# A change to a kernel

A Trainium2 kernel in Tile for eight cores. Each change is traced through the code before it is run; then its result is given, and at the end why.

## The inputs

From the reference program:

~~~python
D_MODEL = 1024
BATCH = 1
SEQ = 256
DEPTH = 2
GRID_W = 64
CTX_LEN = 256
N_EVEN = (DEPTH + 1) // 2
N_ODD = DEPTH // 2
MLA_HEADS = 8
MLA_NOPE = 64
MLA_ROPE = 32
MLA_V = 64
Q_LORA = 256
KV_LORA = 128
Q_BLOCK = 128
POOL_WINDOWS = (2, 4, 8, 16)
POOL_GROUP = 128
POOL_WIDTH = POOL_GROUP * len(POOL_WINDOWS)
RET_HEADS = 8
RET_DK = 128
RET_DV = 256
RET_CHUNK = 128
RET_QK_W = RET_HEADS * RET_DK
RET_V_W = RET_HEADS * RET_DV
D_FF = 4 * D_MODEL
ROPE_BASE = 10000.0
EPS = 1e-6
EVEN_IN = Q_LORA + KV_LORA + MLA_ROPE + POOL_WIDTH
EVEN_MIX = MLA_HEADS * MLA_V + POOL_WIDTH
ODD_IN = 2 * RET_QK_W + 2 * RET_V_W
ODD_MIX = RET_V_W
kernel_name = 'hybrid_mla_pool_retention_dit'
_drawn_inputs = setup_float32
def setup_float32(seed: int = 0) -> dict:
    key = jax.random.key(0)
    keys = jax.random.split(key, 22)
    def nrm(i, shape, scale=1.0):
        return jax.random.normal(keys[i], shape, jnp.float32) * scale
    def gain(i, shape):
        return 1.0 + nrm(i, shape, 0.02)
    D = D_MODEL
    return {
        'x': nrm(0, (BATCH, SEQ, D)),
        'c': nrm(1, (BATCH, D)),
        'ctx': nrm(2, (BATCH, CTX_LEN, D)),
        'c_ctx': nrm(3, (D,)),
        'w_ada': nrm(4, (DEPTH, D, 6 * D), 0.5 * D ** -0.5),
        'b_ada': nrm(5, (DEPTH, 6 * D), 0.02),
        'g_mix_pre': gain(6, (DEPTH, D)),
        'g_mix_post': gain(7, (DEPTH, D)),
        'g_ffn_pre': gain(8, (DEPTH, D)),
        'g_ffn_post': gain(9, (DEPTH, D)),
        'w_ffn_in': nrm(10, (DEPTH, D, D_FF), D ** -0.5),
        'w_ffn_out': nrm(11, (DEPTH, D_FF, D), D_FF ** -0.5),
        'w_in_even': nrm(12, (N_EVEN, D, EVEN_IN), D ** -0.5),
        'g_q_lora': gain(13, (N_EVEN, Q_LORA)),
        'g_kv_lora': gain(14, (N_EVEN, KV_LORA)),
        'w_uq': nrm(15, (N_EVEN, Q_LORA, MLA_HEADS * (MLA_NOPE + MLA_ROPE)), Q_LORA ** -0.5),
        'w_ukv': nrm(16, (N_EVEN, KV_LORA, MLA_HEADS * (MLA_NOPE + MLA_V)), KV_LORA ** -0.5),
        'w_pool': nrm(17, (N_EVEN, len(POOL_WINDOWS), POOL_GROUP, POOL_GROUP), POOL_GROUP ** -0.5),
        'pool_scale': gain(18, (N_EVEN, POOL_WIDTH)),
        'w_out_even': nrm(19, (N_EVEN, EVEN_MIX, D), EVEN_MIX ** -0.5),
        'w_in_odd': nrm(20, (N_ODD, D, ODD_IN), D ** -0.5),
        'w_out_odd': nrm(21, (N_ODD, ODD_MIX, D), ODD_MIX ** -0.5),
    }
def setup_float32(seed=0):
    import zlib
    import numpy as np
    out = dict(_drawn_inputs(seed))
    spreads = {}
    factors = {'g_mix_pre': 4.609,
     'g_mix_post': 6.765,
     'g_ffn_pre': 6.223,
     'g_ffn_post': 6.592,
     'g_q_lora': 8.0,
     'g_kv_lora': 8.0,
     'pool_scale': 8.0}
    for name, (base, spread) in spreads.items():
        noise = np.random.default_rng([zlib.crc32(name.encode()), seed]).standard_normal(out[name].shape)
        drawn = base * np.exp(spread * noise) if base else spread * noise
        out[name] = jnp.asarray(drawn.astype(out[name].dtype))
    for name, factor in factors.items():
        out[name] = (out[name] * factor).astype(out[name].dtype)
    return out
def setup_inputs():
    return {k: jnp.asarray(v).astype(jnp.bfloat16) for k, v in setup_float32(0).items()}
~~~

## The kernel

This version passes the check below.

~~~python
from contextlib import ExitStack
import ml_dtypes
import numpy as np
import concourse.bass as bass
from concourse import mybir
FP = mybir.dt.float32
BF = mybir.dt.bfloat16
ACT = mybir.ActivationFunctionType
ALU = mybir.AluOpType
AX = mybir.AxisListType
MESH = ("core_a", "core_b", "hbm")
GROUPS = [list(range(8))]
NP_BF = ml_dtypes.bfloat16
T = 32
EPS = 1e-6
def input_shard_spec():
    return {
        "x": (None, MESH, None),
        "ctx": (None, MESH, None),
        "c": (None, MESH),
        "c_ctx": (MESH,),
        "w_ada": (None, MESH, None),
        "w_ffn_in": (None, None, MESH),
        "w_ffn_out": (None, MESH, None),
        "w_out_odd": (None, MESH, None),
        "pool_scale": (None, MESH),
    }
def _angles(dim, n):
    half = dim // 2
    quarter = half // 2
    freqs = np.float32(10000.0) ** (-np.arange(0, half, 2, dtype=np.float32) / np.float32(half))
    tok = np.arange(n)
    pos = [(tok // 64).astype(np.float32), (tok % 64).astype(np.float32)]
    ang = np.concatenate([np.tile(p[:, None] * freqs[None, :], (1, 2)) for p in pos], axis=1)
    sign = np.tile(np.concatenate([-np.ones(quarter), np.ones(quarter)]), 2)
    return ang.astype(np.float64), sign
def _partner(dim):
    quarter = dim // 4
    return np.arange(dim) ^ quarter
def _tables():
    t = {}
    scale = (64 + 32) ** -0.5
    ang, sign = _angles(32, 256)
    cos, sin = np.cos(ang).T, (np.sin(ang) * sign).T
    tq = np.zeros((128, 512))
    tq[:64] = scale
    tq[64:96, :256] = cos * scale
    tq[96:, :256] = sin * scale
    tq[64:96, 256:] = scale
    swap = _partner(32)
    tkr = np.zeros((8, 128, 128))
    for r in range(8):
        own = slice(r * T, (r + 1) * T)
        tkr[r, :32, :T] = cos[:, own]
        tkr[r, :32, T:64] = 1.0
        tkr[r, :32, 64:64 + T] = sin[swap][:, own]
    dup = np.zeros((128, 128))
    for j in range(32):
        for dst in (64, 96):
            dup[j, dst + j] = 1.0
            dup[32 + j, dst + swap[j]] = 1.0
    t["ident"] = np.eye(128)
    band = np.zeros((8, 128, 2, 256))
    for r in range(8):
        w = (2, 4, 8, 16)[r // 2]
        m = np.zeros((256, 256))
        for o in range(256):
            lo, hi = max(o - w // 2, 0), min(o + w - w // 2, 256)
            m[lo:hi, o] += 1.0 / (hi - lo)
            m[o, o] -= 1.0
        band[r] = m.reshape(2, 128, 256).transpose(1, 0, 2)
    every = lambda a: np.broadcast_to(a, (8,) + a.shape)
    t["even"] = np.concatenate([tkr, every(dup), every(tq), band.reshape(8, 128, 512)], axis=2)
    ang, sign = _angles(128, 256)
    swap = _partner(128)
    rope = np.concatenate([np.cos(ang).T, (np.sin(ang) * sign).T[swap]], axis=1)
    perm = np.zeros((128, 128))
    perm[np.arange(128), swap] = 1.0
    logs = np.log1p(-np.exp2(-5.0 - np.arange(8, dtype=np.float64)))
    dec = np.zeros((8, 128, 4, 256))
    n = np.arange(256)
    for h in range(8):
        gf, gb = logs[h], logs[7 - h]
        l = np.arange(256)
        ctx = np.exp((n[None, :] + 1 + 255 - l[:, None]) * gf) + np.exp((256 - n[None, :] + l[:, None]) * gb)
        d = n[None, :] - l[:, None]
        lat = np.where(d >= 0, np.exp(np.maximum(d, 0) * gf), np.exp(np.maximum(-d, 0) * gb))
        full = np.concatenate([ctx, lat], axis=0) * 128 ** -0.5
        dec[h] = full.reshape(4, 128, 256).transpose(1, 0, 2)
    t["odd"] = np.concatenate([every(rope), every(perm), dec.reshape(8, 128, 1024)], axis=2)
    return {k: np.ascontiguousarray(v).astype(NP_BF) for k, v in t.items()}
def kernel(tc, ins, outs):
    nc = tc.nc
    V, S, P, SP, G = nc.vector, nc.scalar, nc.tensor, nc.sync, nc.gpsimd
    tab = {k: nc.inline_tensor(v, name=f"tab_{k}") for k, v in _tables().items()}
    pid = SP.partition_id()
    ET = mybir.EngineType
    SYNC = mybir.DependencyInfo(mybir.DependencyClass.Sync, mybir.DependencyReason.DATA)
    with ExitStack() as es:
        sb = es.enter_context(tc.sbuf_pool(name="sb", bufs=1))
        wk = es.enter_context(tc.sbuf_pool(name="wk", bufs=2))
        ps = es.enter_context(tc.psum_pool(name="ps", bufs=1))
        def tile(shape, dt, name):
            return sb.tile(shape, dt, name=name)
        def big(shape, dt=FP):
            return ps.tile(shape, dt, name="big", tag="big", bufs=6)
        def stat(shape, dt=FP):
            return ps.tile(shape, dt, name="stat", tag="stat", bufs=1)
        gate_on = [None]
        def load(t, src, eng=SP):
            i = eng.dma_start(out=t, in_=src)
            if gate_on[0] is not None:
                tc.add_manual_dep(i.ins, gate_on[0].ins.name, SYNC, reason="load window")
            return i
        HPART = ((0, 2), (2, 8))
        YPART = ((0, 4), (4, 6), (6, 8))
        bufs = {}
        def dest(name, shape, dt=BF):
            bufs[name] = tile(shape, dt, "r_" + name)
        dest("modA", [128, 8, 32], FP)
        dest("modB", [128, 8, 48], FP)
        dest("modC", [128, 8, 48], FP)
        dest("modD", [128, 8, 64], FP)
        dest("lora0", [128, 8, 128])
        dest("lora1", [128, 8, 128])
        dest("pool", [128, 8, 64])
        dest("y0lat", [128, 8, T])
        dest("y0ctx", [128, 8, T])
        for n in ("h0lat", "h0ctx", "h1lat", "h1ctx", "h2lat"):
            for i, (k0, k1) in enumerate(HPART):
                dest(n + str(i), [128, 8, (k1 - k0) * T])
        for n in ("f0lat", "f0ctx", "y1lat", "f1lat"):
            for i, (k0, k1) in enumerate(YPART):
                dest(n + str(i), [128, 8, (k1 - k0) * T])
        dest("fin", [128, 8, 256])
        names = list(bufs)
        cc = es.enter_context(
            tc.collective(replica_groups=GROUPS, shared_outs=[bufs[n][:] for n in names], sems=len(names))
        )
        sems = dict(zip(names, cc.sems))
        es.enter_context(tc.manual_schedule(engines={ET.PE, ET.Activation, ET.DVE, ET.SP, ET.Pool}))
        def gather(name, src):
            inc = cc.remote_dma_broadcast_einops(bufs[name][:], src, remote_sem=sems[name], repeat="R p f -> S p R f")
            cc.wait_inc(sems[name], inc, acquire=[bufs[name][:]])
        def alltoall(name, src):
            inc = cc.remote_dma_broadcast_einops(bufs[name][:], src, remote_sem=sems[name], rearrange="R p S f -> S p R f")
            cc.wait_inc(sems[name], inc, acquire=[bufs[name][:]])
        cpair = tile([128, 2], BF, "cpair")
        vec2 = tile([67, 128], BF, "vec2")
        vec1 = tile([96, 128], BF, "vec1")
        xin = tile([64, 1024], BF, "xin")
        ident = tile([128, 128], BF, "ident")
        load(cpair[:, 0:1], ins["c"][0].unsqueeze(1), S)
        load(cpair[:, 1:2], ins["c_ctx"][:].unsqueeze(1), S)
        S.preload_act_table_set("natural_log_exp_and_others")
        wada = [sb.tile([128, 6144], BF, name="wada0", tag="wada0"), None]
        load(wada[0][:, 0:2048], ins["w_ada"][0, :, 0:2048])
        load(xin[0:T, :], ins["x"][0])
        load(ident[:], tab["ident"][:, :])
        load(xin[T:64, :], ins["ctx"][0])
        win = sb.tile([128, 8, 928], BF, name="win", tag="win")
        wsrc = ins["w_in_even"][0].rearrange("(k p) n -> p k n", p=128)
        load(win[:, 0:4, 0:512], wsrc[:, 0:4, 0:512])
        load(win[:, 4:6, 0:512], wsrc[:, 4:6, 0:512])
        for i, g in enumerate(("g_mix_pre", "g_mix_post", "g_ffn_pre", "g_ffn_post")):
            load(vec2[16 * i:16 * i + 16, :], ins[g][:, :].rearrange("l (k p) -> (l k) p", p=128), G)
        load(vec2[64:66, :], ins["g_q_lora"][0].rearrange("(k p) -> k p", p=128), G)
        load(vec2[66:67, :], ins["g_kv_lora"][0:1, :], G)
        load(vec1[:], ins["b_ada"][:, :].rearrange("l (c p) -> (l c) p", p=128), S)
        eps = tile([128, 1], FP, "eps")
        V.memset(eps[:], EPS)
        ones = {}
        for n in (1024, 256, 128):
            ones[n] = tile([128, 128], BF, f"ones{n}")
            V.memset(ones[n][:], 1.0 / n)
        blank = tile([128, 512], BF, "blank")
        V.memset(blank[:], 0.0)
        lsrc = tile([128, 2, T, 2, 2], BF, "lsrc")
        V.memset(lsrc[:], 0.0)
        vv = tile([128, 4, 128], BF, "vv")
        V.memset(vv[:, :, 64:128], 0.0)
        pw = tile([128, 2, 2, 128], BF, "pw")
        V.memset(pw[:, :, :, 0:64], 0.0)
        wk2 = tile([128, 128], BF, "wk2")
        V.memset(wk2[:, 64:128], 0.0)
        psc_b = tile([128, 1], BF, "psc_b")
        V.memset(psc_b[0:64, :], 1.0)
        pwarm = ps.tile([128, 512], FP, name="pwarm", tag="pwarm", bufs=1)
        def warm(n, w=512):
            for _ in range(n):
                P.matmul(pwarm[:, 0:w], lhsT=blank[:, 0:128], rhs=blank[:, 0:w], start=True, stop=True)
        def rstd(dst, src_ps):
            lg = wk.tile([128, dst.free_size()], FP, name="lg", tag="lg%d" % dst.free_size())
            S.activation(lg[:], src_ps, ACT.Ln, bias=eps[:], scale=1.0)
            S.activation(dst, lg[:], ACT.Exp, scale=-0.5)
        warm(7)
        cond = tile([128, 2], BF, "cond")
        ce = tile([128, 2], FP, "ce")
        S.activation(ce[:], cpair[:], ACT.Exp, scale=-1.0)
        V.tensor_scalar_add(ce[:], ce[:], 1.0)
        V.reciprocal(ce[:], ce[:])
        V.tensor_mul(cond[:], ce[:], cpair[:])
        modT = [tile([128, 48, 2], FP, f"modT{l}") for l in range(2)]
        bT = tile([128, 96], FP, "bT")
        def ada_part(name, parts):
            n = sum(c1 - c0 for _, c0, c1 in parts)
            pm = big([128, n, 2])
            o = 0
            for l, c0, c1 in parts:
                for c in range(c0, c1):
                    P.matmul(pm[:, o, :], lhsT=wada[l][:, c * 128:(c + 1) * 128], rhs=cond[:], start=True, stop=True)
                    o += 1
            src = tile([128, n * 2], FP, "s_" + name)
            i = V.tensor_copy(src[:], pm[:].rearrange("p c s -> p (c s)"))
            gather(name, src[:])
            return i
        def ada_sum(name, parts):
            o = 0
            for l, c0, c1 in parts:
                m = modT[l][:, c0:c1, :]
                n = c1 - c0
                V.tensor_reduce(out=m.rearrange("p c s -> p (c s)"), in_=bufs[name][:, :, 2 * o:2 * (o + n)].rearrange("p r f -> p f r"), axis=AX.X, op=ALU.add)
                V.tensor_add(m, m, bT[:, 48 * l + c0:48 * l + c1].unsqueeze(2).to_broadcast([128, n, 2]))
                o += n
        def gain1(l, v, gi, name):
            a = tile([128, 8, 2], FP, name)
            V.scalar_tensor_tensor(out=a[:], in0=modT[l][:, 8 * v:8 * v + 8, :], scalar=1.0,
                                   in1=gT(gi, l).unsqueeze(2).to_broadcast([128, 8, 2]), op0=ALU.add, op1=ALU.mult)
            return a
        def gate(l, v, gi, name):
            a = tile([128, 8, 2], FP, name)
            V.tensor_mul(a[:], modT[l][:, 8 * v:8 * v + 8, :], gT(gi, l).unsqueeze(2).to_broadcast([128, 8, 2]))
            return a
        PA, PB, PC, PD = [(0, 0, 16)], [(0, 16, 40)], [(0, 40, 48), (1, 0, 16)], [(1, 16, 48)]
        gate_on[0] = ada_part("modA", PA)
        load(win[:, 6:8, 0:512], wsrc[:, 6:8, 0:512])
        even = tile([128, 1280], BF, "even")
        tabe = lambda a, b: tab["even"][bass.ds(pid, 1), :, a:b].rearrange("a p f -> (a p) f")
        load(even[:, 0:768], tabe(0, 768))
        tkr, dup, tq = even[:, 0:128], even[:, 128:256], even[:, 256:768]
        band = even[:, 768:1280].rearrange("p (c f) -> p c f", c=2)
        wq = tile([128, 2, 96], BF, "wq")
        load(wq[:], ins["w_uq"][0, :, bass.ds(pid * 96, 96)].rearrange("(k p) n -> p k n", p=128))
        wkv = tile([128, 128], BF, "wkv")
        load(wkv[:], ins["w_ukv"][0, :, bass.ds(pid * 128, 128)])
        load(win[:, :, 512:928], wsrc[:, :, 512:928])
        load(even[:, 768:1280], tabe(768, 1280))
        wpool = tile([128, 64], BF, "wpool")
        load(wpool[:], ins["w_pool"][0, bass.ds(pid // 2, 1), :, bass.ds((pid % 2) * 64, 64)].rearrange("a p f -> (a p) f"))
        load(wada[0][:, 2048:5120], ins["w_ada"][0, :, 2048:5120])
        px = big([128, 8, 64], BF)
        for k in range(8):
            P.transpose(px[:, k, :], xin[:, k * 128:(k + 1) * 128], ident[0:64, 0:64])
        res = [tile([128, 8, T], FP, f"res{s}") for s in range(2)]
        sqx = tile([128, 8, 64], BF, "sqx")
        S.activation(sqx[:], px[:], ACT.Square)
        pss = stat([128, 64])
        for k in range(8):
            P.matmul(pss[:], lhsT=ones[1024][:], rhs=sqx[:, k, :], start=k == 0, stop=k == 7)
        pv = stat([128, 164], BF)
        P.transpose(pv[:, 0:67], vec2[:], ident[0:67, 0:67])
        P.transpose(pv[:, 68:164], vec1[:], ident[0:96, 0:96])
        warm(8)
        rx = tile([128, 64], FP, "rx")
        rstd(rx[:], pss[:])
        vT = tile([128, 67], FP, "vT")
        gT = lambda i, l: vT[:, 16 * i + 8 * l:16 * i + 8 * l + 8]
        xh = sb.tile([128, 8, 64], FP, name="xh", tag="xh")
        V.tensor_mul(xh[:], px[:], rx[:].unsqueeze(1).to_broadcast([128, 8, 64]))
        V.tensor_copy(bT[:], pv[:, 68:164])
        V.tensor_copy(vT[:], pv[:, 0:67])
        for s in range(2):
            S.copy(res[s][:], px[:, :, s * T:(s + 1) * T])
        ada_sum("modA", PA)
        A = gain1(0, 1, 0, "A01")
        hb = tile([128, 8, 2, T], BF, "hb")
        ht = xh[:].rearrange("p k (s t) -> p k s t", s=2)
        bc = lambda t: t.unsqueeze(3).to_broadcast([128, 4, 2, T])
        for q in range(2):
            r = slice(4 * q, 4 * q + 4)
            V.tensor_mul(ht[:, r], ht[:, r], bc(A[:, r]))
            V.tensor_add(hb[:, r], ht[:, r], bc(modT[0][:, r, :]))
        pu = [big([128, n, 64]) for n in (3, 1, 4)]
        cols = [0, 128, 256, 384, 416, 544, 672, 800]
        def latent(m):
            i, o = (0, m) if m < 3 else (1, 0) if m == 3 else (2, m - 4)
            for k in range(8):
                P.matmul(pu[i][:, o, :], lhsT=win[:, k, cols[m]:cols[m] + 128], rhs=hb[:, k, :, :].rearrange("p s t -> p (s t)"), start=k == 0, stop=k == 7)
        for m in range(3):
            latent(m)
        squ = tile([128, 3, 64], BF, "squ")
        S.activation(squ[:], pu[0][:], ACT.Square)
        psu = stat([128, 2, 64])
        latent(3)
        for k in range(2):
            P.matmul(psu[:, 0, :], lhsT=ones[256][:], rhs=squ[:, k, :], start=k == 0, stop=k == 1)
        P.matmul(psu[:, 1, :], lhsT=ones[128][:], rhs=squ[:, 2, :], start=True, stop=True)
        ru = tile([128, 2, 64], FP, "ru")
        rstd(ru[:].rearrange("p a b -> p (a b)"), psu[:].rearrange("p a b -> p (a b)"))
        st = lambda a: a.rearrange("p (s t) -> p s t", s=2)
        ls = lambda c: lsrc[:, c // 2, :, :, c % 2].rearrange("p t s -> p s t")
        for q in range(2):
            V.tensor_mul(ls(1)[32 * q:32 * q + 32], st(pu[1][0:32, 0, :]), st(tkr[0:32, 64 * q:64 * q + 64]))
        wq2 = tile([128, 2, 128], BF, "wq2")
        for i, c in enumerate((2, 0, 1)):
            gate_on[0] = V.tensor_mul(ls((0, 2, 3)[i]), st(pu[0][:, c, :]), st(ru[:, c // 2, :]))
            if i != 1:
                n = i // 2
                gather(f"lora{n}", lsrc[:, n].rearrange("p t s c -> p (t s c)"))
        for m in range(4, 8):
            latent(m)
        load(psc_b[64:128, :], ins["pool_scale"][0].unsqueeze(1))
        wlast = sb.tile([128, 8192], BF, name="wfull", tag="wlast")
        wfull = wlast[:].rearrange("p (r n) -> p r n", r=8)
        def load_full(n, h):
            load(wfull[64 * h:64 * h + 64, :, 512 * n:512 * n + 512],
                 ins["w_out_even"][0, 512 * h:512 * h + 512, 512 * n:512 * n + 512].rearrange("(r p) n -> p r n", p=64))
        load_full(0, 0)
        V.tensor_scalar_mul(wk2[:, 0:64], wkv[:, 0:64], vT[:, 66:67])
        for k in range(2):
            V.tensor_scalar_mul(wq2[:, k, 0:96], wq[:, k, :], vT[:, 64 + k:65 + k])
        for h in range(2):
            for a in range(2):
                o = 96 + 16 * h + 8 * a
                i = 64 + 16 * h + 8 * (1 - a)
                V.tensor_copy(wq2[:, :, o:o + 8], wq2[:, :, i:i + 8])
        psrc = tile([128, 8, T, 2], BF, "psrc")
        for j in range(2):
            gate_on[0] = S.copy(psrc[:].rearrange("p (g j) t s -> p g j s t", j=2)[:, :, j],
                                pu[2][:].rearrange("p g (s t) -> p g s t", s=2))
        alltoall("pool", psrc[:].rearrange("p a t s -> p a (t s)"))
        wv2 = tile([128, 64], BF, "wv2")
        V.tensor_scalar_mul(wv2[:], wkv[:, 64:128], vT[:, 66:67])
        load_full(0, 1)
        load_full(1, 0)
        load_full(1, 1)
        wfi = [tile([128, 8, 512], BF, "wfi0"), None]
        wfo = [tile([128, 4, 1024], BF, "wfo0"), None]
        def load_in(l, h):
            load(wfi[l][:, :, 256 * h:256 * h + 256], ins["w_ffn_in"][l].rearrange("(k p) n -> p k n", p=128)[:, :, 256 * h:256 * h + 256])
        def load_out(l, h):
            load(wfo[l][:, 2 * h:2 * h + 2, :], ins["w_ffn_out"][l].rearrange("(k p) n -> p k n", p=128)[:, 2 * h:2 * h + 2, :])
        warm(3)
        lora = [bufs[f"lora{i}"][:].rearrange("p r (t s c) -> p (r t) s c", c=2, s=2) for i in range(2)]
        tokens = lambda c, s: lora[c // 2][:, :, s, c % 2]
        qT = [tile([128, 256], BF, f"qT{s}") for s in range(2)]
        kT = tile([128, 512], BF, "kT")
        def queries(s):
            pq = big([128, 256])
            for k in range(2):
                P.matmul(pq[:], lhsT=wq2[:, k, :], rhs=tokens(2 + k, s), start=k == 0, stop=k == 1)
            V.tensor_mul(qT[s][:], pq[:], tq[:, s * 256:(s + 1) * 256])
        def keys(i, s):
            pk = big([128, 256])
            P.matmul(pk[:], lhsT=wk2[:], rhs=tokens(0, s), start=True, stop=False)
            P.matmul(pk[:], lhsT=dup, rhs=tokens(1, s), start=False, stop=True)
            S.copy(kT[:, i * 256:(i + 1) * 256], pk[:])
        keys(0, 1)
        keys(1, 0)
        queries(0)
        queries(1)
        scL = [big([128, 512]) for j in range(2)]
        for j in range(2):
            P.matmul(scL[j][:], lhsT=qT[0][:, j * 128:(j + 1) * 128], rhs=kT[:], start=True, stop=True)
        pvv = big([128, 4, 64])
        for c in range(4):
            s, half = (1, c) if c < 2 else (0, c - 2)
            P.matmul(pvv[:, c, :], lhsT=lora[0][:, 128 * half:128 * half + 128, s, 0], rhs=wv2[:], start=True, stop=True)
        S.copy(vv[:, :, 0:64], pvv[:])
        pool = bufs["pool"][:].rearrange("p r (t s) -> p (r t) s", s=2)
        ppw = big([128, 2, 2, 64])
        for s in range(2):
            for half in range(2):
                P.matmul(ppw[:, s, half, :], lhsT=pool[:, 128 * half:128 * half + 128, s], rhs=wpool[:], start=True, stop=True)
        scC = big([128, 2, 256])
        for j in range(2):
            P.matmul(scC[:, j, :], lhsT=qT[1][:, j * 128:(j + 1) * 128], rhs=kT[:, 0:256], start=True, stop=True)
        el = [tile([128, 512], BF, f"e0{j}") for j in range(2)]
        dl = [tile([128, 1], FP, f"den0{j}") for j in range(2)]
        nl = [tile([128, 1], FP, f"nm0{j}") for j in range(2)]
        nc_ = tile([128, 2], FP, "nm1")
        ec = tile([128, 2, 256], BF, "e1")
        dc = tile([128, 2], FP, "den1")
        psc = tile([128, 1], FP, "psc")
        mixT = [tile([128, 256], BF, f"mixT{s}") for s in range(2)]
        ptL = tile([128, 4, 256], BF, "ptL")
        ptC = tile([128, 2, 256], BF, "ptC")
        def peak(j):
            V.tensor_reduce(out=nl[j][:], in_=scL[j][:], axis=AX.X, op=ALU.max, negate=True)
        def expo(j):
            S.activation(el[j][:], scL[j][:], ACT.Exp, bias=nl[j][:], accum_out=dl[j][:])
        def weigh(j):
            V.reciprocal(dl[j][:], dl[j][:])
            V.tensor_scalar_mul(el[j][:], el[j][:], dl[j][:])
        def turn(j):
            pt = big([128, 4, 128], BF)
            for c in range(4):
                P.transpose(pt[:, c, :], el[j][:, c * 128:(c + 1) * 128], ident[:])
            return pt
        peak(0)
        expo(0)
        peak(1)
        expo(1)
        S.copy(pw[:, :, :, 64:128], ppw[:])
        V.tensor_copy(psc[:], psc_b[:])
        weigh(0)
        weigh(1)
        warm(2)
        for j in range(2):
            pt = turn(j)
            V.tensor_copy(ptL[:, :, j * 128:(j + 1) * 128], pt[:])
        gate_on[0] = ada_part("modB", PB)
        V.tensor_reduce(out=nc_[:], in_=scC[:], axis=AX.X, op=ALU.max, negate=True)
        def mix(s, pt, nk):
            pmix = big([128, 256])
            for c in range(2):
                P.matmul(pmix[:], lhsT=pw[:, s, c, :], rhs=band[:, c, :], start=c == 0, stop=False)
            for c in range(nk):
                P.matmul(pmix[:], lhsT=vv[:, c, :], rhs=pt[:, c, :], start=False, stop=c == nk - 1)
            i = S.activation(mixT[s][:], pmix[:], ACT.Copy, scale=psc[:])
            alltoall(("y0lat", "y0ctx")[s], mixT[s][:].rearrange("p (a t) -> p a t", a=8))
            return i
        gate_on[0] = mix(0, ptL, 4)
        load_in(0, 0)
        load_in(0, 1)
        load(wada[0][:, 5120:6144], ins["w_ada"][0, :, 5120:6144])
        for j in range(2):
            S.activation(ec[:, j, :], scC[:, j, :], ACT.Exp, bias=nc_[:, j:j + 1], accum_out=dc[:, j:j + 1])
        V.reciprocal(dc[:], dc[:])
        for j in range(2):
            V.tensor_scalar_mul(ec[:, j, :], ec[:, j, :], dc[:, j:j + 1])
        def merge(name, half):
            py = big([128, 4, T])
            for i, (k0, k1) in enumerate(YPART):
                if k0 // 4 == half:
                    for r in range(8):
                        P.matmul(py[:, k0 - 4 * half:k1 - 4 * half, :].rearrange("p k t -> p (k t)"), lhsT=ident[:], rhs=bufs[name + str(i)][:, r, :], start=r == 0, stop=r == 7)
            return py
        def owned(name, half):
            py = big([128, 4, T])
            for m in range(4):
                for r in range(8):
                    P.matmul(py[:, m, :], lhsT=wfull[:, r, (4 * half + m) * 128:(4 * half + m + 1) * 128], rhs=bufs[name][:, r, :], start=r == 0, stop=r == 7)
            return py
        def mean_square(sq, name):
            p = stat([128, T])
            for k in range(8):
                P.matmul(p[:], lhsT=ones[1024][:], rhs=sq[:, k, :], start=k == 0, stop=k == 7)
            r = tile([128, T], FP, name)
            rstd(r[:], p[:])
            return r[:].unsqueeze(1).to_broadcast([128, 8, T])
        col = lambda t, s: t[:, :, s:s + 1].to_broadcast([128, 8, T])
        def chain(s, name, halves, gt, hname, a=None, b=None, token_major=False):
            z = wk.tile([128, 8, T], FP, name="z", tag="z")
            sq = wk.tile([128, 8, T], BF, name="sq", tag="sq")
            for i, half in enumerate(halves):
                py = half()
                o = slice(4 * i, 4 * i + 4)
                S.activation(sq[:, o], py[:], ACT.Square)
                V.tensor_mul(z[:, o], py[:], col(gt, s)[:, o])
                yield None
            r = mean_square(sq, "r" + name)
            yield None
            V.tensor_mul(z[:], z[:], r)
            if hname is None:
                xo = tile([128, 8, T], BF, "xo")
                V.tensor_add(xo[:], res[s][:], z[:])
                yield xo
                return
            V.tensor_add(res[s][:], res[s][:], z[:])
            u = wk.tile([128, 8, T], FP, name="u", tag="u")
            sq = wk.tile([128, 8, T], BF, name="sq", tag="sq")
            V.tensor_mul(sq[:], res[s][:], res[s][:])
            V.tensor_mul(u[:], res[s][:], col(a, s))
            yield None
            r = mean_square(sq, "r" + hname)
            yield None
            for n, (k0, k1) in enumerate(HPART):
                o = slice(k0, k1)
                h = tile([128, (k1 - k0) * T], BF, f"s_{hname}{n}")
                hv = h[:].rearrange("p (t k) -> p k t", k=k1 - k0) if token_major else h[:].rearrange("p (k t) -> p k t", k=k1 - k0)
                if b is None:
                    i = V.tensor_mul(hv, u[:, o], r[:, o])
                else:
                    V.tensor_mul(u[:, o], u[:, o], r[:, o])
                    i = V.tensor_add(hv, u[:, o], col(b, s)[:, o])
                gather(hname + str(n), h[:])
            yield i
        def part(parts, k):
            return next((i, k - k0, k1 - k0) for i, (k0, k1) in enumerate(parts) if k0 <= k < k1)
        def hview(name):
            def at(k):
                i, o, n = part(HPART, k)
                return bufs[name + str(i)][:].rearrange("p r (k t) -> p r k t", k=n)[:, :, o, :]
            return at
        def shift(l, bb, o):
            pb = stat([128, 4, 2])
            for c in range(4):
                for k in range(8):
                    P.matmul(pb[:, c, :], lhsT=wfi[l][:, k, c * 128:(c + 1) * 128], rhs=bb[:, k, :], start=k == 0, stop=k == 7)
            S.copy(o[:], pb[:])
        def outlet(name):
            src = [sb.tile([128, 8, k1 - k0, T], BF, name=f"s_{name}{i}", tag=f"s_part{i}", bufs=3) for i, (k0, k1) in enumerate(YPART)]
            def at(c, n=1):
                i, o, _ = part(YPART, c)
                return src[i][:, :, o, :] if n == 1 else src[i][:, :, o:o + n, :]
            def done(c):
                i, o, n = part(YPART, c)
                if o == n - 1:
                    alltoall(name + str(i), src[i][:].rearrange("p s j t -> p s (j t)"))
            at.done = done
            return at
        def project(name, w, rhs, nk, ahead=0):
            out = outlet(name)
            def mm(py, c, k0, k1):
                for k in range(k0, k1):
                    P.matmul(py[:], lhsT=w(k)[:, c * 128:(c + 1) * 128], rhs=rhs(k), start=k == 0, stop=k == nk - 1)
            pys = [big([128, 256]) for _ in range(ahead)]
            for c in range(ahead):
                mm(pys[c], c, 0, nk - 1)
            yield None
            for c in range(8):
                if c < ahead:
                    py = pys[c]
                    mm(py, c, nk - 1, nk)
                else:
                    py = big([128, 256])
                    mm(py, c, 0, nk)
                i = py[:].rearrange("p (s t) -> p s t", s=8)
                o = out(c)
                last = S.copy(o, i) if c % 2 else V.tensor_copy(o, i)
                out.done(c)
                yield last
        def ffn(l, s, hname, fname, bias):
            h = hview(hname)
            hid = sb.tile([128, 4, 256], BF, name=f"hid{l}{s}", tag="hid", bufs=2)
            phs = [big([128, 256]) for c in range(4)]
            def mm(c, k0, k1):
                for k in range(k0, k1):
                    P.matmul(phs[c][:], lhsT=wfi[l][:, k, c * 128:(c + 1) * 128], rhs=h(k), start=k == 0, stop=k == 7)
            for c in range(4):
                mm(c, 0, 2)
                yield None
            for c in range(4):
                ph = phs[c]
                mm(c, 2, 5)
                yield None
                mm(c, 5, 8)
                yield None
                rl = wk.tile([128, 256], BF, name="rl", tag="rl")
                S.activation(rl[:], ph[:], ACT.Relu, bias=bias[:, c, s:s + 1])
                V.tensor_mul(hid[:, c, :], rl[:], rl[:])
                yield None
            yield from project(fname, lambda k: wfo[l][:, k, :], lambda k: hid[:, k, :], 4, ahead=3)
        def run(g, n=99):
            last = None
            for _ in range(n):
                try:
                    last = next(g)
                except StopIteration:
                    break
            return last
        ada_sum("modB", PB)
        G01 = gate(0, 2, 1, "G01")
        A02 = gain1(0, 4, 2, "A02")
        B02 = tile([128, 8, 2], BF, "B02")
        V.tensor_copy(B02[:], modT[0][:, 24:32, :])
        gl = chain(0, "y0lat", [lambda h=h: owned("y0lat", h) for h in range(2)], G01, "h0lat", A02)
        run(gl, 2)
        ptc = big([128, 2, 2, 128], BF)
        for j in range(2):
            for c in range(2):
                P.transpose(ptc[:, c, j, :], ec[:, j, c * 128:(c + 1) * 128], ident[:])
        V.tensor_copy(ptC[:], ptc[:].rearrange("p c j t -> p c (j t)"))
        run(gl, 1)
        mix(1, ptC, 2)
        warm(2)
        run(gl, 2)
        gate_on[0] = run(gl, 1)
        load_out(0, 0)
        load_out(0, 1)
        wada[1] = sb.tile([128, 6144], BF, name="wada1", tag="win")
        load(wada[1][:, 0:2048], ins["w_ada"][1, :, 0:2048])
        gc = chain(1, "y0ctx", [lambda h=h: owned("y0ctx", h) for h in range(2)], G01, "h0ctx", A02)
        run(gc, 2)
        b02 = tile([128, 4, 2], FP, "b02")
        f = ffn(0, 0, "h0lat", "f0lat", b02)
        run(f, 1)
        run(gc, 1)
        run(f, 3)
        shift(0, B02, b02)
        run(gc, 1)
        run(f, 2)
        run(gc, 1)
        run(f, 3)
        gate_on[0] = run(gc)
        wodd = ins["w_in_odd"][0].rearrange("(k p) n -> p k n", p=128)
        wqk = tile([128, 2, 8, 128], BF, "wqk")
        load(wqk[:, 1], wodd[:, :, bass.ds(pid * 128 + 1024, 128)])
        load(wqk[:, 0], wodd[:, :, bass.ds(pid * 128, 128)])
        gate_on[0] = run(f)
        wlate = sb.tile([128, 6144], BF, name="wlate", tag="wada0")
        wv = tile([128, 8, 257], BF, "wv")
        wg = wlate[:, 0:2048].rearrange("p (k n) -> p k n", k=8)
        woo = wlate[:, 2048:4096].rearrange("p (k n) -> p k n", k=2)
        ada_part("modC", PC)
        load(wv[:, :, 0:256], wodd[:, :, bass.ds(pid * 256 + 2048, 256)])
        load(wg, wodd[:, :, bass.ds(pid * 256 + 4096, 256)])
        odd = tile([128, 1664], BF, "odd")
        load(odd[:], tab["odd"][bass.ds(pid, 1), :, :].rearrange("a p f -> (a p) f"))
        rope, perm = odd[:, 0:512].rearrange("p (c f) -> p c f", c=2), odd[:, 512:640]
        dec = odd[:, 640:1664].rearrange("p (c f) -> p c f", c=4)
        f = ffn(0, 1, "h0ctx", "f0ctx", b02)
        run(f, 4)
        ada_sum("modC", PC)
        G02 = gate(0, 5, 3, "G02")
        A11 = gain1(1, 1, 0, "A11")
        B11 = modT[1][:, 0:8, :]
        gl = chain(0, "f0lat", [lambda h=h: merge("f0lat", h) for h in range(2)], G02, "h1lat", A11, B11, token_major=True)
        run(gl, 2)
        run(f, 1)
        run(gl, 1)
        run(f, 1)
        run(gl, 1)
        run(f, 6)
        run(gl, 1)
        run(f, 3)
        run(gl, 1)
        run(f, 2)
        wvm = tile([128, 8], FP, "wvm")
        for k in range(8):
            gate_on[0] = run(f, 1)
            junk = wk.tile([128, 256], BF, name="junk", tag="rl")
            S.activation(junk[:], wv[:, k, 0:256], ACT.Copy, accum_out=wvm[:, k:k + 1])
        V.tensor_scalar_mul(wv[:, :, 256:257], wvm[:].unsqueeze(2), -1.0 / 256)
        load(wada[1][:, 2048:6144], ins["w_ada"][1, :, 2048:6144])
        load(woo, ins["w_out_odd"][0].rearrange("(k p) n -> p k n", p=128))
        wlast2 = sb.tile([128, 8192], BF, name="wlast2", tag="wlast")
        wfi[1] = wlast2[:, 0:4096].rearrange("p (k n) -> p k n", k=8)
        wfo[1] = wlast2[:, 4096:8192].rearrange("p (k n) -> p k n", k=4)
        def tview(name):
            def at(k):
                i, o, n = part(HPART, k)
                return bufs[name + str(i)][:].rearrange("p r (t k) -> p (r t) k", k=n)[:, :, o]
            return at
        hl, hc = tview("h1lat"), tview("h1ctx")
        vr = tile([128, 4, 256], BF, "vr")
        krT = tile([128, 512], BF, "krT")
        qrT = tile([128, 256], BF, "qrT")
        def value_mm(pv2, h, j, k0, k1):
            for k in range(k0, k1):
                P.matmul(pv2[:], lhsT=h(k)[:, 128 * j:128 * j + 128], rhs=wv[:, k, :], start=k == 0, stop=k == 7)
        def values(h, j, c):
            pv2 = big([128, 257])
            value_mm(pv2, h, j, 0, 8)
            centered(pv2, c)
        def centered(pv2, c):
            vm = wk.tile([128, 1], FP, name="vm", tag="vm")
            V.tensor_copy(vm[:], pv2[:, 256:257])
            S.activation(vr[:, c, :], pv2[:, 0:256], ACT.Identity, bias=vm[:])
        def raw_mm(pr, i, h, k0=0, k1=8):
            for k in range(k0, k1):
                P.matmul(pr[:], lhsT=wqk[:, i, k, :], rhs=h(k), start=k == 0, stop=k == 7)
        def spread(pr):
            t = wk.tile([128, 2, 256], BF, name="rt", tag="rt")
            V.tensor_mul(t[:], pr[:].unsqueeze(1).to_broadcast([128, 2, 256]), rope)
            return t
        def roped(t, dst):
            pr = big([128, 256])
            P.matmul(pr[:], lhsT=ident[:], rhs=t[:, 0, :], start=True, stop=False)
            P.matmul(pr[:], lhsT=perm, rhs=t[:, 1, :], start=False, stop=True)
            S.copy(dst, pr[:])
        pg = big([128, 2, 256])
        def gates(j):
            for k in range(8):
                P.matmul(pg[:, j, :], lhsT=wg[:, k, j * 128:(j + 1) * 128], rhs=hl(k), start=k == 0, stop=k == 7)
        prk = big([128, 256])
        raw_mm(prk, 1, hl)
        tk = spread(prk)
        gc = chain(1, "f0ctx", [lambda h=h: merge("f0ctx", h) for h in range(2)], G02, "h1ctx", A11, B11, token_major=True)
        run(gc, 2)
        prq = big([128, 256])
        raw_mm(prq, 0, hl, 0, 4)
        run(gc, 1)
        raw_mm(prq, 0, hl, 4, 8)
        roped(tk, krT[:, 256:512])
        gates(0)
        run(gc, 1)
        tq_ = spread(prq)
        run(gc, 1)
        gates(1)
        roped(tq_, qrT[:])
        gate_on[0] = run(gc)
        load_in(1, 0)
        load_in(1, 1)
        load_out(1, 0)
        load_out(1, 1)
        gs = tile([128, 2, 256], BF, "gs")
        ge = sb.tile([128, 2, 256], FP, name="ge", tag="ge")
        S.activation(ge[:], pg[:], ACT.Exp, scale=-1.0)
        V.tensor_scalar_min(ge[:], ge[:], 1e18)
        pr = tile([128, 4, 256], BF, "pr")
        values(hl, 0, 2)
        def scores(m):
            sc = big([128, 2, 256])
            for j in range(2):
                c = 2 * m + j
                P.matmul(sc[:, j, :], lhsT=krT[:, c * 128:(c + 1) * 128], rhs=qrT[:], start=True, stop=True)
            V.tensor_mul(pr[:, 2 * m:2 * m + 2, :], sc[:], dec[:, 2 * m:2 * m + 2, :])
        scores(1)
        values(hl, 1, 3)
        S.activation(ge[:], ge[:], ACT.Ln, bias=1.0)
        S.activation(ge[:], ge[:], ACT.Exp, scale=-1.0)
        V.tensor_mul(gs[:], pg[:], ge[:])
        ada_part("modD", PD)
        po = [big([128, 256]) for d in range(2)]
        def attend(d, c, start=False, stop=False):
            P.matmul(po[d][:], lhsT=vr[:, c, d * 128:(d + 1) * 128], rhs=pr[:, c, :], start=start, stop=stop)
        for d in range(2):
            attend(d, 2, start=True)
            attend(d, 3)
        pkc = big([128, 256])
        pvc = [big([128, 257]) for j in range(2)]
        raw_mm(pkc, 1, hc, 0, 2)
        for j in range(2):
            value_mm(pvc[j], hc, j, 0, 2)
        raw_mm(pkc, 1, hc, 2, 8)
        S.copy(krT[:, 0:256], pkc[:])
        value_mm(pvc[0], hc, 0, 2, 8)
        centered(pvc[0], 0)
        scores(0)
        value_mm(pvc[1], hc, 1, 2, 8)
        centered(pvc[1], 1)
        sqo = tile([128, 2, 256], BF, "sqo")
        og = tile([128, 2, 256], BF, "og")
        for d in range(2):
            attend(d, 0)
        for d in range(2):
            attend(d, 1, stop=True)
            S.activation(sqo[:, d, :], po[d][:], ACT.Square)
            V.tensor_mul(og[:, d, :], po[d][:], gs[:, d, :])
        pvar = stat([128, 256])
        for d in range(2):
            P.matmul(pvar[:], lhsT=ones[256][:], rhs=sqo[:, d, :], start=d == 0, stop=d == 1)
        ro = tile([128, 256], BF, "ro")
        rstd(ro[:], pvar[:])
        out = outlet("y1lat")
        yo = tile([128, 2, 256], BF, "yo")
        V.tensor_mul(yo[:], og[:], ro[:].unsqueeze(1).to_broadcast([128, 2, 256]))
        for f in range(2):
            py = big([128, 2, 256])
            for j in range(2):
                c = 2 * f + j
                for k in range(2):
                    P.matmul(py[:, j, :], lhsT=woo[:, k, c * 128:(c + 1) * 128], rhs=og[:, k, :], start=k == 0, stop=k == 1)
            V.tensor_mul(out(2 * f, 2).rearrange("p s j t -> p j s t"),
                         py[:].rearrange("p j (s t) -> p j s t", s=8),
                         ro[:].rearrange("p (s t) -> p s t", s=8).unsqueeze(1).to_broadcast([128, 2, 8, T]))
            out.done(2 * f + 1)
        warm(2)
        for c in range(4, 8):
            py = big([128, 256])
            for k in range(2):
                P.matmul(py[:], lhsT=woo[:, k, c * 128:(c + 1) * 128], rhs=yo[:, k, :], start=k == 0, stop=k == 1)
            S.copy(out(c), py[:].rearrange("p (s t) -> p s t", s=8))
            out.done(c)
        ada_sum("modD", PD)
        G11 = gate(1, 2, 1, "G11")
        A12 = gain1(1, 4, 2, "A12")
        G12 = gate(1, 5, 3, "G12")
        warm(3)
        B12 = tile([128, 8, 2], BF, "B12")
        V.tensor_copy(B12[:], modT[1][:, 24:32, :])
        b12 = tile([128, 4, 2], FP, "b12")
        shift(1, B12, b12)
        gl = chain(0, "y1lat", [lambda h=h: merge("y1lat", h) for h in range(2)], G11, "h2lat", A12)
        run(gl, 2)
        warm(2)
        run(gl, 1)
        warm(4)
        run(gl, 2)
        warm(8)
        run(gl, 1)
        run(ffn(1, 0, "h2lat", "f1lat", b12))
        warm(2)
        gl = chain(0, "f1lat", [lambda h=h: merge("f1lat", h) for h in range(2)], G12, None)
        run(gl, 3)
        warm(3)
        xo = run(gl, 1)
        pf = big([128, 2, 128], BF)
        for k in range(8):
            j, kk = k // 2, k % 2
            P.transpose(pf[32 * j:32 * j + 32, kk, :], xo[:, k, :], ident[:], tile_position=(0, 32 * j))
        fs = tile([128, 256], BF, "fs")
        V.tensor_copy(fs[:], pf[:].rearrange("p a b -> p (a b)"))
        gather("fin", fs[:])
        ov = outs[0][0].rearrange("(r t) (j f) -> j t r f", t=T, j=4)
        for j in range(4):
            (SP, S)[j % 2].dma_start(out=ov[j], in_=bufs["fin"][32 * j:32 * j + 32, :, :])
~~~

## The check

Each version is built for the chip and then run in the instruction-level simulator with its race detector on. The run must end, and the outputs must be finite and agree with the reference within bounds. A version can fail by a data race, a semaphore race, a deadlock, NaN or inf, wrong values, a read of memory that it has not written, or a refusal by the build. The simulator fills memory that was never written with NaN and refuses most reads of bytes that still belong to an earlier tile. Tile gives a tile its slot at its first write; tiles of one tag take their slots in the order in which the code first writes them, while other ready work may be reordered; a deadlock over slots is found when the kernel is built.

## Change 1, to the kernel above

~~~diff
--- before.py
+++ after.py
@@ -120,7 +120,8 @@
         dest("modA", [128, 8, 32], FP)
         dest("modB", [128, 8, 48], FP)
         dest("modC", [128, 8, 48], FP)
-        dest("modD", [128, 8, 64], FP)
+        dest("modD", [128, 8, 32], FP)
+        dest("modE", [128, 8, 32], FP)
         dest("lora0", [128, 8, 128])
         dest("lora1", [128, 8, 128])
         dest("pool", [128, 8, 64])
@@ -231,7 +232,7 @@
             a = tile([128, 8, 2], FP, name)
             V.tensor_mul(a[:], modT[l][:, 8 * v:8 * v + 8, :], gT(gi, l).unsqueeze(2).to_broadcast([128, 8, 2]))
             return a
-        PA, PB, PC, PD = [(0, 0, 16)], [(0, 16, 40)], [(0, 40, 48), (1, 0, 16)], [(1, 16, 48)]
+        PA, PB, PC, PD, PE = [(0, 0, 16)], [(0, 16, 40)], [(0, 40, 48), (1, 0, 16)], [(1, 16, 32)], [(1, 32, 48)]
         gate_on[0] = ada_part("modA", PA)
         load(win[:, 6:8, 0:512], wsrc[:, 6:8, 0:512])
         even = tile([128, 1280], BF, "even")
@@ -600,14 +601,15 @@
         load(wqk[:, 0], wodd[:, :, bass.ds(pid * 128, 128)])
         gate_on[0] = run(f)
         wlate = sb.tile([128, 6144], BF, name="wlate", tag="wada0")
-        wv = tile([128, 8, 257], BF, "wv")
+        wv = wlate[:, 4096:6144].rearrange("p (k n) -> p k n", k=8)
         wg = wlate[:, 0:2048].rearrange("p (k n) -> p k n", k=8)
         woo = wlate[:, 2048:4096].rearrange("p (k n) -> p k n", k=2)
         ada_part("modC", PC)
-        load(wv[:, :, 0:256], wodd[:, :, bass.ds(pid * 256 + 2048, 256)])
+        load(wv, wodd[:, :, bass.ds(pid * 256 + 2048, 256)])
         load(wg, wodd[:, :, bass.ds(pid * 256 + 4096, 256)])
         odd = tile([128, 1664], BF, "odd")
         load(odd[:], tab["odd"][bass.ds(pid, 1), :, :].rearrange("a p f -> (a p) f"))
+        load(wada[1][:, 2048:4096], ins["w_ada"][1, :, 2048:4096])
         rope, perm = odd[:, 0:512].rearrange("p (c f) -> p c f", c=2), odd[:, 512:640]
         dec = odd[:, 640:1664].rearrange("p (c f) -> p c f", c=4)
         f = ffn(0, 1, "h0ctx", "f0ctx", b02)
@@ -622,18 +624,25 @@
         run(gl, 1)
         run(f, 1)
         run(gl, 1)
-        run(f, 6)
+        wvm = tile([128, 8], FP, "wvm")
+        def wv_mean(k0, k1):
+            for k in range(k0, k1):
+                junk = wk.tile([128, 256], BF, name="junk", tag="junk")
+                S.activation(junk[:], wv[:, k, :], ACT.Copy, scale=-1.0 / 256, accum_out=wvm[:, k:k + 1])
+        run(f, 4)
+        wv_mean(0, 2)
+        run(f, 3)
+        wv_mean(2, 4)
+        run(f, 1)
         run(gl, 1)
-        run(f, 3)
+        run(f, 1)
         run(gl, 1)
         run(f, 2)
-        wvm = tile([128, 8], FP, "wvm")
+        wv_mean(4, 8)
         for k in range(8):
             gate_on[0] = run(f, 1)
-            junk = wk.tile([128, 256], BF, name="junk", tag="rl")
-            S.activation(junk[:], wv[:, k, 0:256], ACT.Copy, accum_out=wvm[:, k:k + 1])
-        V.tensor_scalar_mul(wv[:, :, 256:257], wvm[:].unsqueeze(2), -1.0 / 256)
-        load(wada[1][:, 2048:6144], ins["w_ada"][1, :, 2048:6144])
+            V.tensor_scalar_add(wv[:, k, :], wv[:, k, :], wvm[:, k:k + 1])
+        load(wada[1][:, 4096:6144], ins["w_ada"][1, :, 4096:6144])
         load(woo, ins["w_out_odd"][0].rearrange("(k p) n -> p k n", p=128))
         wlast2 = sb.tile([128, 8192], BF, name="wlast2", tag="wlast")
         wfi[1] = wlast2[:, 0:4096].rearrange("p (k n) -> p k n", k=8)
@@ -651,13 +660,9 @@
             for k in range(k0, k1):
                 P.matmul(pv2[:], lhsT=h(k)[:, 128 * j:128 * j + 128], rhs=wv[:, k, :], start=k == 0, stop=k == 7)
         def values(h, j, c):
-            pv2 = big([128, 257])
+            pv2 = big([128, 256])
             value_mm(pv2, h, j, 0, 8)
-            centered(pv2, c)
-        def centered(pv2, c):
-            vm = wk.tile([128, 1], FP, name="vm", tag="vm")
-            V.tensor_copy(vm[:], pv2[:, 256:257])
-            S.activation(vr[:, c, :], pv2[:, 0:256], ACT.Identity, bias=vm[:])
+            S.copy(vr[:, c, :], pv2[:])
         def raw_mm(pr, i, h, k0=0, k1=8):
             for k in range(k0, k1):
                 P.matmul(pr[:], lhsT=wqk[:, i, k, :], rhs=h(k), start=k == 0, stop=k == 7)
@@ -667,9 +672,8 @@
             return t
         def roped(t, dst):
             pr = big([128, 256])
-            P.matmul(pr[:], lhsT=ident[:], rhs=t[:, 0, :], start=True, stop=False)
-            P.matmul(pr[:], lhsT=perm, rhs=t[:, 1, :], start=False, stop=True)
-            S.copy(dst, pr[:])
+            P.matmul(pr[:], lhsT=perm, rhs=t[:, 1, :], start=True, stop=True)
+            V.tensor_add(dst, pr[:], t[:, 0, :])
         pg = big([128, 2, 256])
         def gates(j):
             for k in range(8):
@@ -677,6 +681,7 @@
         prk = big([128, 256])
         raw_mm(prk, 1, hl)
         tk = spread(prk)
+        ada_part("modD", PD)
         gc = chain(1, "f0ctx", [lambda h=h: merge("f0ctx", h) for h in range(2)], G02, "h1ctx", A11, B11, token_major=True)
         run(gc, 2)
         prq = big([128, 256])
@@ -685,6 +690,7 @@
         raw_mm(prq, 0, hl, 4, 8)
         roped(tk, krT[:, 256:512])
         gates(0)
+        ada_part("modE", PE)
         run(gc, 1)
         tq_ = spread(prq)
         run(gc, 1)
@@ -712,7 +718,6 @@
         S.activation(ge[:], ge[:], ACT.Ln, bias=1.0)
         S.activation(ge[:], ge[:], ACT.Exp, scale=-1.0)
         V.tensor_mul(gs[:], pg[:], ge[:])
-        ada_part("modD", PD)
         po = [big([128, 256]) for d in range(2)]
         def attend(d, c, start=False, stop=False):
             P.matmul(po[d][:], lhsT=vr[:, c, d * 128:(d + 1) * 128], rhs=pr[:, c, :], start=start, stop=stop)
@@ -720,17 +725,17 @@
             attend(d, 2, start=True)
             attend(d, 3)
         pkc = big([128, 256])
-        pvc = [big([128, 257]) for j in range(2)]
+        pvc = [big([128, 256]) for j in range(2)]
         raw_mm(pkc, 1, hc, 0, 2)
         for j in range(2):
             value_mm(pvc[j], hc, j, 0, 2)
         raw_mm(pkc, 1, hc, 2, 8)
         S.copy(krT[:, 0:256], pkc[:])
         value_mm(pvc[0], hc, 0, 2, 8)
-        centered(pvc[0], 0)
+        S.copy(vr[:, 0, :], pvc[0][:])
         scores(0)
         value_mm(pvc[1], hc, 1, 2, 8)
-        centered(pvc[1], 1)
+        S.copy(vr[:, 1, :], pvc[1][:])
         sqo = tile([128, 2, 256], BF, "sqo")
         og = tile([128, 2, 256], BF, "og")
         for d in range(2):
@@ -765,19 +770,20 @@
             S.copy(out(c), py[:].rearrange("p (s t) -> p s t", s=8))
             out.done(c)
         ada_sum("modD", PD)
+        ada_sum("modE", PE)
         G11 = gate(1, 2, 1, "G11")
         A12 = gain1(1, 4, 2, "A12")
         G12 = gate(1, 5, 3, "G12")
-        warm(3)
         B12 = tile([128, 8, 2], BF, "B12")
         V.tensor_copy(B12[:], modT[1][:, 24:32, :])
         b12 = tile([128, 4, 2], FP, "b12")
-        shift(1, B12, b12)
+        warm(5)
         gl = chain(0, "y1lat", [lambda h=h: merge("y1lat", h) for h in range(2)], G11, "h2lat", A12)
         run(gl, 2)
         warm(2)
         run(gl, 1)
-        warm(4)
+        shift(1, B12, b12)
+        warm(2)
         run(gl, 2)
         warm(8)
         run(gl, 1)
~~~

### Trace

1. Hunks in order.
- `modD` becomes `[128, 8, 32]` and `modE` `[128, 8, 32]` is added; `cc` gets one more semaphore.
- `PD` becomes `(1, 16, 32)` and `PE` is `(1, 32, 48)`.
- `wv` becomes a view of `wlate` columns 4096:6144, 256 wide.
- `load(wv, ...)` changes, and a load of `wada[1]` 2048:4096 is added.
- `wv_mean` is added with tag `junk`; the `run` counts change; `wv` is centred in place; the last `wada[1]` load narrows to 4096:6144.
- `values` uses 256 columns and `centered` goes away.
- `roped` uses one matmul and a vector add.
- `ada_part("modD")` and `ada_part("modE")` move earlier.
- `pvc` is 256 wide with plain copies.
- `ada_sum("modE")` is added, `shift(1, ...)` moves later, and the `warm` counts change.

2. Modulation shapes. For `PD`, n = 16, so `src` is `[128, 32]` and each of eight peers fills 32 columns, 8 x 32, which matches `modD`. `PE` gives the same for `modE`. `ada_sum("modD", PD)` reads columns 0:32 and writes `modT[1]` 16:32 with `bT` 64:80. `ada_sum("modE", PE)` writes 32:48 with `bT` 80:96. The readers are `G11` (16:24), `B12` (24:32), `A12` (32:40) and `G12` (40:48), and all stand after both sums. The local name `PE` does not touch `ET.PE`, which is an attribute. Each buffer is sent once on its own entry of `sems`, since `sems=len(names)` and `dict(zip(names, cc.sems))` grow together. There are 4+2+1+2+10+12+1 = 32 names before and 33 now, against the 256 hardware semaphores on the core, of which some are reserved. Two sends therefore never meet one wait.

3. Weight bytes for `modD` and `modE`. Chunks c = 16..31 read `wada[1]` columns 2048:4096. These are written by the new load after `odd`, ahead of the `modD` matmuls in code order. Chunks 32..47 read 4096:6144, written by `load(wada[1][:, 4096:6144], ...)` after the loop and before `ada_part("modE", PE)`. Could these loads depend on work behind `modD`? Their `gate_on[0]` is the end of the first `ffn` and the last `run(f, 1)` of the second; both precede. No cycle appears. The old tile of tag `win` was already retired for the 0:2048 load.

4. `wv` inside `wlate`. The view holds 2048 columns = 8 x 256, beside `wg` at 0:2048 and `woo` at 2048:4096, so they are disjoint and end exactly at 6144. The first write of `wlate` is now `load(wv, ...)`. It must wait for the last reader of `wada0`, the matmuls of c = 40..47 in `ada_part("modC", PC)`, which come before it. Those need `wada[0]` 5120:6144, loaded earlier on SP. So the load cannot block its own predecessor. The source slice is `[128, 8, 256]`, equal to `wv`.

5. Centering arithmetic. `wv_mean` computes Copy(-x/256) and adds it along 256 columns, giving the negative row mean in fp32 `wvm[:, k]`. The Trainium skill's page "ScalarE activation tables: per-element evaluation and per-set limits" has the accumulator adding the fp32 results, after scale and function, so the sign and factor hold. Calls (0,2), (2,4), (4,8) cover k = 0..7 once. Then `V.tensor_scalar_add(wv[:, k, :], wv[:, k, :], wvm[:, k:k+1])` subtracts the mean for k = 0 through 7. Before, column 256 carried minus the mean and became the bias after the matmul; h·(W − mean) equals h·W − h·mean. What changes is one more bf16 rounding of each weight, the size of the rounding it already had. That stays small.

6. Hazards of the in-place add. Scalar reads of `wv[:, k, :]` precede the vector write in code, and Tile tracks the dependency on `wvm` anyway. Source and destination are identical addresses, so the shifted-overlap problem of the 2-port mode does not arise. The first PE read of `wv` is `values(hl, 0, 2)`, after the loop. `junk` has its own tag with two slots and no reader, so each slot frees after its write.

7. Step counts. The second `ffn` yields 4 + 12, then `project` yields one more before its eight outputs: 17. The old calls were 4+1+1+6+3+2 = 17; the new ones are 4+1+1+4+3+1+1+2 = 17. Hence each of the eight `run(f, 1)` calls returns a real instruction for `gate_on[0]`. The `gl` chain runs 2+1+1+1+1 = 6, its six yields, so both `h1lat` gathers are issued before `raw_mm(prk, 1, hl)`.

8. `big` slots, six in all. During `f`, `phs` holds four and each `merge` adds one, read before the next. Moving the fifth `gl` step past f step 14 touches only `stat`. Around the new parts: `prk` is read by `spread` before `modD`'s `pm` is written, and `pm` is copied at once. Then two merges and `prq` follow, then `pr` in `roped`, then `pg` at its first write in `gates(0)`. At `modE` the live ones are `prq`, `pg`, `pm`: three. Later `po` x2, `pkc`, `pvc` x2 make five; `pkc` is copied before `scores(0)` writes its `sc`, so the peak is five. Six slots suffice, and with `stat` and `pwarm` that fills the eight banks.

9. Accumulation bits. `prq` is half accumulated while a merge and `pr` are written, and `pg` is half filled when `modE` runs; each sits in its own bank, so no `start=True` elsewhere clears its bits. `gates(1)` starting in `pg`'s bank leaves the finished half's data alone.

10. `roped`. The sum is now perm·t1 in PSUM plus `t[:, 0, :]` from SBUF, the same value as the identity matmul gave. One tensor input comes from PSUM and one from SBUF, within the limit of one PSUM tensor input that the Trainium skill's PSUM page gives for VectorE. Output goes to bf16 SBUF. `krT[:, 256:512]` and `qrT` are complete before `scores(1)`. Tag `rt` has two slots for `tk` and `tq_`.

11. Removed `centered`. Its callers were `values` and two places after `pvc`; all three now copy 256 columns into `vr`. Chunks 2, 3, 0, 1 are each written before `attend` reads them. No use of column 256 remains.

12. `shift(1, ...)` after the third `gl` step. `stat` has one slot. The third step writes `p` and `rstd` reads it before the yield; `shift` then writes `pb` and `S.copy` reads it; the next `mean_square` follows. `B12` is written before, `wfi[1]` is loaded, and `b12` is read first in `ffn(1, ...)` later. That order stands.

13. Space. `wv` gives back 4112 bytes per partition, `junk` takes 2 x 512, and the `mod` buffers total the same. SBUF use falls.

14. Weighing: no fault was found. The riskiest new access is the `modE` matmuls' read of `wada[1]` 4096:6144, closed by the narrowed load placed before them, with a gate that precedes both. Next is the in-place centering, closed by the loop over all eight k ahead of `values`. The remaining doubt lies in unseen scheduling of the collective helper. The forecast is a pass.

Verdict before the run: it passes the check (chance of passing: 88 in 100).

### Result

The version passed the check.

## Why change 1 passed

A near version read memory that it had not written, or went out of bounds:

~~~text
concourse.bass_interp.WorkerFailure: Worker process crashed during simulation: 3 (exit code 1), 4 (exit code 1), 5 (exit code 1), 6 (exit code 1), 8 (exit code 1)
Worker 3 raised RuntimeError: Attempt to read data for sbuf tensor r_f0ctx2_130 (id: 31) accessed memory that's uninitialized
(The other workers' errors are in this exception's `raised`, and on stderr.)
~~~

From that version to this one:

~~~diff
--- before.py
+++ after.py
@@ -638,5 +638,5 @@
         run(f, 1)
         run(gl, 1)
-        run(f, 1)
+        run(f, 2)
         wv_mean(4, 8)
         for k in range(8):
~~~

The change spreads the second `ffn` over new `run` counts, and those counts could most easily have broken it. The generator yields 4 times, then 3 x 4 = 12 times, once at the head of `project`, and 8 times for the output chunks: 25 in all. This version asks for 4+1+1+4+3+1+1+2 = 17 steps before the loop and 8 in it, so chunk 7 runs. At chunk 7 `out.done(c)` meets `o == n - 1` for part (6, 8) and sends `f0ctx2`.

The near version had `run(f, 1)` before `wv_mean(4, 8)`, hence 16 + 8 = 24 steps. The loop's first step was the bare yield of `project` and its last was chunk 6. Nothing resumed `f`, so neither the `alltoall` of `f0ctx2` nor its `cc.wait_inc` was ever issued. `merge("f0ctx", 1)` still reads `bufs["f0ctx2"]`. With no count announced, that read had nothing to wait for, and it met a buffer that was never written: the message names `r_f0ctx2_130` as uninitialized. `run(f, 2)` supplies the missing step. The rule comes from the code, since a generator's trailing work exists only if it is resumed that far; the message confirms it.

On a chip. No chip run of this version is shown, and a pass in the simulator leaves that open.

The trace in hindsight. The forecast was right. Step 7 decided it: 17 steps before the loop, recounted and correct, against the near version's 16. It drew only the gate values from that count and did not say that the eighth chunk sends `f0ctx2`.

Step 9 is false where it says `prq` is half accumulated "while a merge and pr are written". Both merges of `gc` run before `prq`, and `pr` follows its k = 4..7; between the halves stands only the third `gc` step, which writes `stat`.

The pass settles for the simulator the slot order of step 8, the gates of step 3 and the helper doubt of step 14, which was a guess about unprinted scheduling.

To carry over. When a change redistributes steps of a generator whose last steps send data, add up all `run` counts against its yields and check that the step holding the final send is reached before the buffer's reader.
